# A change to a kernel

A Trainium2 kernel in raw Bass. Each change is traced through the code before it is run; then its result is given, and at the end why.

## The inputs

From the reference program:

~~~python
D_MODEL = 1024
BATCH = 1
SEQ = 256
DEPTH = 2
N_EVEN = (DEPTH + 1) // 2
N_ODD = DEPTH // 2
MEM_LEN = 256
NORM_EPS = 1e-6
MLA_HEADS = 8
MLA_NOPE = 64
MLA_ROPE = 32
MLA_QK = MLA_NOPE + MLA_ROPE
MLA_V = 64
MLA_Q_RANK = 384
MLA_KV_RANK = 256
ROPE_BASE = 10000.0
Q_BLOCK = 128
RW_HEADS = 8
RW_HEAD = 64
RW_DIM = RW_HEADS * RW_HEAD
RW_DECAY_LORA = 64
RW_AAA_LORA = 64
RW_GATE_LORA = 128
RW_LN_EPS = 64e-5
MLA_IN = MLA_Q_RANK + MLA_KV_RANK + MLA_ROPE
RW_IN = 3 * RW_DIM + RW_DECAY_LORA + RW_AAA_LORA + RW_GATE_LORA
EVEN_IN = MLA_IN + RW_IN
EVEN_MIX = MLA_HEADS * MLA_V + RW_DIM
SSM_INNER = 2 * D_MODEL
SSM_HEAD = 64
SSM_HEADS = SSM_INNER // SSM_HEAD
SSM_GROUPS = 4
SSM_STATE = 128
SSM_CONV = 4
SSM_CHUNK = 256
SSM_CONV_DIM = SSM_INNER + 2 * SSM_GROUPS * SSM_STATE
ODD_IN = SSM_INNER + SSM_CONV_DIM + SSM_HEADS
X_HEADS = 4
X_HEAD = 128
X_DIM = X_HEADS * X_HEAD
FFN_HIDDEN = -((-8 * D_MODEL) // (3 * 256)) * 256
EPS = 1e-6
CONV_WIDTH = 4
LRU_BLOCKS = 8
def setup_inputs(seed=0):
    out = dict(first_inputs(seed))
    for name, value in second_inputs(seed + 1).items():
        if name != "x":
            out[name + "_2"] = value
    return out
def setup_inputs(seed=0):
    import zlib
    import numpy as np
    out = dict(_drawn_inputs(seed))
    spreads = {}
    factors = {'mla_q_norm': 3.19,
     'mla_q_hnorm': 3.383,
     'mla_k_hnorm': 4.449,
     'xa_norm_x': 3.919,
     'xa_norm_mem': 2.769,
     'xa_q_hnorm': 3.499,
     'xa_k_hnorm': 3.944,
     'ln_mix_2': 2.69,
     'ln_ffn_2': 2.677,
     'e_lru_b_a_2': 8.0,
     'e_lru_b_i_2': 4.09,
     'e_q_norm_2': 8.0,
     'e_k_norm_2': 8.0,
     'e_sinks_2': 24.368,
     'o_out_norm_2': 21.594}
    for name, (base, spread) in spreads.items():
        noise = np.random.default_rng([zlib.crc32(name.encode()), seed]).standard_normal(out[name].shape)
        drawn = base * np.exp(spread * noise) if base else spread * noise
        out[name] = jnp.asarray(drawn.astype(out[name].dtype))
    for name, factor in factors.items():
        out[name] = (out[name] * factor).astype(out[name].dtype)
    return out
~~~

## The kernel

This version passes the check below. Parts that the changes do not touch are left out, as marked.

~~~python
from contextlib import ExitStack
import numpy as np
import concourse.bass as bass
from concourse import mybir
F32 = mybir.dt.float32
F32R = mybir.dt.float32r
I32 = mybir.dt.int32
U32 = mybir.dt.uint32
ALU = mybir.AluOpType
ACT = mybir.ActivationFunctionType
AX = mybir.AxisListType.X
P = 128
T = 256
TT = T // P
D = 1024
KD = D // P
# ... lines 17 to 56 left out
    at, where = 0, {}
# ... lines 58 to 75 left out
    at, where = 0, {}
# ... lines 77 to 90 left out
        self.new_semaphore, self.engine, self.sem, self.count = new_semaphore, engine, None, 0
    def enter(self, stage):
        self.sem, self.count = self.new_semaphore(f"{stage}_{self.engine}_done"), 0
    def tick(self):
        self.count += 1
        return self.sem, 1
    def at(self):
        return self.sem, self.count
class Bank:
    def __init__(self, ap):
        self.ap, self.free = ap, None
class Slot:
    def __init__(self, ap, low, sem):
        self.ap, self.low, self.sem, self.loads, self.free, self.lent = ap, low, sem, 0, None, False
def build(nc, a, out, stages=None):
    with ExitStack() as ctx:
# ... lines 107 to 130 left out
        psum = ctx.enter_context(nc.psum_tensor("banks", [P, BANKS * BANK], F32))
# ... lines 132 to 142 left out
        def const(name):
            at, n = CONST_AT[name]
            return consts[:, at:at + n]
        ident = const("ident")
        banks = [Bank(psum[:, b * BANK:(b + 1) * BANK]) for b in range(BANKS)]
        turn = [0]
        def take_bank():
            turn[0] += 1
            return banks[(turn[0] - 1) % BANKS]
# ... lines 152 to 160 left out
        def room(cols, dt=F32):
# ... lines 162 to 176 left out
        def room3(n, m):
            return room(n * m).rearrange("p (n m) -> p n m", m=m)
        V, S, M, G = (Lane(new_semaphore, n) for n in ("vector", "scalar", "tensor", "gpsimd"))
        block = ctx.enter_context(nc.Block())
# ... lines 181 to 193 left out
            def _(dve):
                for due in unseen(dve, before):
                    dve.wait_ge(*due)
            @block.scalar
            def _(act):
                for due in unseen(act, before):
                    act.wait_ge(*due)
            @block.tensor
            def _(pe):
                for due in unseen(pe, before):
                    pe.wait_ge(*due)
            @block.gpsimd
            def _(pool):
                for due in unseen(pool, before):
                    pool.wait_ge(*due)
# ... lines 209 to 216 left out
                    def _(sp):
                        sp.dma_start(dst, src, allow_slow_non_contiguous=True).then_inc(self.sem, 16)
                    return dst
                @block.gpsimd
                def _(pool):
                    pool.dma_start(dst, src, allow_slow_non_contiguous=True).then_inc(self.sem, 16)
# ... lines 223 to 238 left out
            def _(sp):
                for due in unseen(sp, slot.free):
                    sp.wait_ge(*due)
                sp.dma_start(view, src.rearrange("(k p) n -> p k n", p=shape3[0])).then_inc(slot.sem, 16)
            slot.loads += 1
            return slot, view, low, (slot.sem, 16 * slot.loads)
        def transpose_tiles(src, n_k, ready, dst, gain=None, gain_ready=None):
            marks = []
            for k0 in range(0, n_k, 2):
# ... lines 248 to 258 left out
                turned = M.at()
# ... lines 260 to 277 left out
        def transpose_split(src, n_k, ready, high, low, gain, gain_ready):
            for k0 in range(0, n_k, 2):
# ... lines 280 to 290 left out
                turned = M.at()
                part = lambda k: bank.ap[:, (k - k0) * T:(k - k0 + 1) * T]
# ... lines 293 to 319 left out
            def _(pool):
                for due in unseen(pool, ready):
                    pool.wait_ge(*due)
                pool.tensor_tensor(x, x, const("minus_half")[:, 0:n], ALU.pow).then_inc(*G.tick())
# ... lines 324 to 337 left out
            def _(dve):
                dve.wait_ge(*summed)
                dve.tensor_scalar(rstd, rstd, 1.0 / n, eps, ALU.mult, ALU.add).then_inc(*V.tick())
            return rstd, reciprocal_root(rstd, TT, V.at())
        def norm_rows(src, n, ready, eps=EPS):
            rstd, have = row_rstd(src, n, ready, eps)
            scaled = room3(TT, n)
# ... lines 345 to 351 left out
        def norm_turned(src, n, ready, dst, gain, gain_ready):
            scaled, have = norm_rows(src, n, ready)
# ... lines 354 to 378 left out
        def split_piece(view, low_view, shape, landed, after=None):
# ... lines 380 to 384 left out
            def _(act):
                for due in unseen(act, landed, piece_free[at], after):
                    act.wait_ge(*due)
                act.copy(high, view).then_inc(*S.tick())
# ... lines 389 to 392 left out
                    def _(dve):
                        dve.wait_ge(*rounded)
                        dve.tensor_tensor(low_view, view, high.bitcast(F32), ALU.subtract).then_inc(*V.tick())
                    return V.at()
                @block.gpsimd
                def _(pool):
                    pool.wait_ge(*rounded)
                    pool.tensor_tensor(low_view, view, high.bitcast(F32), ALU.subtract).then_inc(*G.tick())
# ... lines 401 to 407 left out
        def project_parts(lhs, n_k, w, n_cols, ready, take, first_col=0, after=None, during={}):
# ... lines 409 to 424 left out
            for i, (c0, n, k0, k1) in enumerate(pieces):
                run_ahead(i, len(pieces), split_one, split, parts_ready)
                if k0 == 0:
                    two = [take_bank() for _ in range(TT)]
# ... lines 429 to 446 left out
        def project_few(w, first_col, n, ready, dst):
# ... lines 448 to 451 left out
            bank, bank2 = take_bank(), take_bank()
# ... lines 453 to 462 left out
            def _(act):
                act.wait_ge(*have)
                act.copy(turned_sb[0:n, :], bank.ap[0:n, 0:T]).then_inc(*S.tick())
# ... lines 466 to 477 left out
            def _(dve):
                dve.wait_ge(*have)
                dve.tensor_copy(dst, bank2.ap[:, 0:TT * n].rearrange("p (t n) -> p t n", t=TT)).then_inc(*V.tick())
# ... lines 481 to 488 left out
                    def _(act):
                        act.wait_ge(*mark)
                        act.copy(dst[:, t, c0:c0 + n], ps).then_inc(*S.tick())
                    return S.at()
                @block.vector
                def _(dve):
                    dve.wait_ge(*mark)
                    dve.tensor_copy(dst[:, t, c0:c0 + n], ps).then_inc(*V.tick())
# ... lines 497 to 500 left out
            def _(dve):
                dve.wait_ge(*mark)
                dve.tensor_tensor(h[:, t, c0:c0 + n], h[:, t, c0:c0 + n], ps, ALU.add).then_inc(*V.tick())
# ... lines 504 to 542 left out
        def attention(q, k, v, heads, d, dv, scale, y, ready, mask=None, causal=False, sink=None):
            bufs = [{n: room(512) for n in ("qk", "s", "p", "pt")} for _ in range(2)]
            small4 = [{n: room(TT) for n in ("m", "nm", "sum", "es")} for _ in range(4)]
            copied, weights, inverse, turned_p = {}, {}, {}, {}
            qk_used, p_used, pt_used, sum_used = {}, {}, {}, {}
            def turn_qk(i):
# ... lines 549 to 559 left out
                turned = M.at()
                @block.scalar
                def _(act):
                    for due in unseen(act, turned, qk_used.get(i - 2)):
                        act.wait_ge(*due)
                    act.copy(qk[0:d, :], bank.ap[0:d, :]).then_inc(*S.tick())
# ... lines 566 to 609 left out
            def turn_weights(i):
# ... lines 611 to 631 left out
                turned = M.at()
                p_used[i] = M.at()
                @block.scalar
                def _(act):
                    for due in unseen(act, turned, pt_used.get(i - 2)):
                        act.wait_ge(*due)
                    act.copy(b["pt"], bank.ap).then_inc(*S.tick())
# ... lines 639 to 670 left out
        def invert(groups):
            r4 = lambda ap: ap.rearrange("p (g n) -> p g n", g=4)
            wide = lambda ap: ap.unsqueeze(1).to_broadcast([P, 4, P])
            for g in groups:
                @block.vector
                def _(dve):
                    for due in unseen(dve, g["ready"]):
                        dve.wait_ge(*due)
                    dve.tensor_tensor(r4(g["X"]), r4(g["N"].ap), wide(const("pair")), ALU.mult).then_inc(*V.tick())
                    dve.tensor_tensor(r4(g["XT"]), g["NT"], wide(const("pair_t")), ALU.mult).then_inc(*V.tick())
                    dve.wait_ge(*V.at())
                    dve.tensor_tensor(r4(g["X"]), r4(g["X"]), wide(ident), ALU.add).then_inc(*V.tick())
                    dve.tensor_tensor(r4(g["XT"]), r4(g["XT"]), wide(ident), ALU.add).then_inc(*V.tick())
                g["N"].free = V.at()
                g["have"] = V.at()
            for n, s in enumerate(LEVELS):
                for g in groups:
                    @block.gpsimd
                    def _(pool):
                        for due in unseen(pool, g["ready"], g.get("level_used")):
                            pool.wait_ge(*due)
                        pool.tensor_tensor(r4(g["NL"]), g["NT"], wide(const(f"level{s}")), ALU.mult).then_inc(*G.tick())
# ... lines 693 to 705 left out
                    def _(act):
# ... lines 707 to 709 left out
                        act.copy(g["Y"], bank.ap).then_inc(*S.tick())
# ... lines 711 to 737 left out
        def mla_and_rwkv():
            QR, KVR, RO, NO, HD = 384, 256, 32, 64, 96
            H = 8
            RW = 512
# ... lines 742 to 756 left out
            def _(dve):
                dve.wait_ge(rest_sem, 16)
            @block.scalar
            def _(act):
                act.wait_ge(rest_sem, 16)
            @block.tensor
            def _(pe):
                pe.wait_ge(rest_sem, 16)
            @block.gpsimd
            def _(pool):
                pool.wait_ge(rest_sem, 16)
# ... lines 768 to 780 left out
            def _(dve):
# ... lines 782 to 786 left out
                for t in range(TT):
                    dve.tensor_scalar(ang[:, t, :], const("inv_freq"), posf[:, t:t + 1], None, ALU.mult).then_inc(*V.tick())
# ... lines 789 to 807 left out
            def _(act):
                act.wait_ge(*reduced)
                for x in tables:
                    act.activation(x, x, ACT.Sin).then_inc(*S.tick())
# ... lines 812 to 829 left out
            for half in range(2):
                product = memory_product(0, half, mem_ready[0], shifted)
# ... lines 832 to 837 left out
            def _(pool):
                for due in unseen(pool, kv_have):
                    pool.wait_ge(*due)
                for t in range(TT):
                    pool.tensor_copy(kh[t][:, :, 0:NO], kvh[t][:, :, 0:NO]).then_inc(*G.tick())
                    pool.tensor_copy(kh[t][:, :, NO:HD], proj[:, t, QR + KVR:MI].unsqueeze(1).to_broadcast([P, H, RO])
# ... lines 844 to 847 left out
            for xh in (qh, kh):
                for t in range(TT):
                    cos, sin = (x[:, t, :].unsqueeze(1).to_broadcast([P, H, 16]) for x in tables)
# ... lines 851 to 853 left out
            attention(lambda t, i: qh[t][:, i, :], lambda t, i: kh[t][:, i, :], lambda t, i: kvh[t][:, i, NO:128],
                      H, HD, 64, HD ** -0.5, lambda i: y[:, :, i * 64:(i + 1) * 64], rotated,
                      mask=const("causal"), causal=True)
            rwkv(proj[:, :, MI:IN], y[:, :, RW:2 * RW], keep, loaded, lambda half: memory_product(1, half, mem_ready[1], shifted))
            y_have = both()
            turned = transpose_split(y, KD, y_have, *x_parts, None, None)
            project_parts(x_parts, KD, a["ev_w_out"][0], D, turned, add_to_h, after=y_have)
        def rwkv_load(have, shared):
            RW = 512
            par = Params("rwkv", by_sync=True)
            @block.sync
            def _(sp):
                for due in unseen(sp, have):
                    sp.wait_ge(*due)
# ... lines 868 to 876 left out
        def rwkv_shift(p, have):
# ... lines 878 to 885 left out
            def _(dve):
                for due in unseen(dve, slot.free):
                    dve.wait_ge(*due)
                dve.memset(prev[0:1, 0, :], 0.0).then_inc(*V.tick())
# ... lines 890 to 898 left out
            def write(par, mu):
                @block.vector
                def _(dve):
# ... lines 902 to 907 left out
                    dve.tensor_tensor(prev, prev, mu.unsqueeze(1).to_broadcast([P, TT, wide]), ALU.mult).then_inc(*V.tick())
# ... lines 909 to 912 left out
        def rwkv(p, y, keep, loaded, memory_half):
            RW, H, N = 512, 8, 64
# ... lines 915 to 917 left out
            decay, lr, gate, kk = (room3(TT, RW) for _ in range(4))
# ... lines 919 to 930 left out
            for j, w in enumerate(widths):
                bank = take_bank()
                @block.tensor
                def _(pe):
# ... lines 935 to 937 left out
                    for t in range(TT):
                        last = pe.transpose(bank.ap[0:w, t * P:(t + 1) * P], lora[:, t, j * 64:j * 64 + w], ident)
                    last.then_inc(*M.tick())
                turned = M.at()
                @block.vector
                def _(dve):
                    for due in unseen(dve, shifted):
                        dve.wait_ge(*due)
                    dve.wait_ge(*turned)
                    dve.tensor_copy(lT[0:w, j, :], bank.ap[0:w, 0:T]).then_inc(*V.tick())
                bank.free = V.at()
            turned = V.at()
            for j, (w, dst, bias) in enumerate(((64, decay, rows["rw_w0"]), (64, lr, rows["rw_a0"]), (128, gate, None))):
                wt = w2a2[j] if j < 2 else g2
                for t in range(TT):
                    bank = take_bank()
                    @block.tensor
                    def _(pe):
                        for due in unseen(pe, bank.free):
                            pe.wait_ge(*due)
                        pe.wait_ge(*turned)
# ... lines 959 to 973 left out
            def _(act):
                act.wait_ge(*have)
                act.activation(decay, decay, ACT.Sigmoid).then_inc(*S.tick())
                act.activation(lr, lr, ACT.Sigmoid).then_inc(*S.tick())
# ... lines 978 to 981 left out
            both_tiles = lambda x: x.unsqueeze(1).to_broadcast([P, TT, RW])
            norm = room(TT * H)
            @block.vector
            def _(dve):
                dve.wait_ge(*sig)
                dve.tensor_scalar(decay, decay, -float(np.exp(-0.5)), None, ALU.mult).then_inc(*V.tick())
                dve.tensor_tensor(kk, k, both_tiles(rows["rw_k_k"]), ALU.mult).then_inc(*V.tick())
                dve.wait_ge(*V.at())
                dve.tensor_tensor(scratch, kk, kk, ALU.mult).then_inc(*V.tick())
# ... lines 991 to 994 left out
                dve.tensor_scalar(scratch, lr, 1.0, None, ALU.subtract).then_inc(*V.tick())
# ... lines 996 to 1002 left out
            def _(dve):
                dve.wait_ge(*root)
                dve.tensor_tensor(by_head(kk), by_head(kk), norm.unsqueeze(2).to_broadcast([P, TT * H, N]),
                                  ALU.mult).then_inc(*V.tick())
            have_kk = V.at()
            up, down = room3(TT, RW), room3(TT, RW)
            for t in range(TT):
                bank = take_bank()
                @block.tensor
                def _(pe):
                    for due in unseen(pe, bank.free, log_decay):
                        pe.wait_ge(*due)
                    pe.matmul(bank.ap, const("upto_mid"), decay[:, t, :], start=True, stop=True).then_inc(*M.tick())
                have = M.at()
                @block.scalar
                def _(act):
                    act.wait_ge(*have)
                    act.activation(up[:, t, :], bank.ap, ACT.Exp).then_inc(*S.tick())
                    act.activation(down[:, t, :], bank.ap, ACT.Exp, scale=-1.0).then_inc(*S.tick())
                @block.vector
                def _(dve):
                    for due in unseen(dve, S.at()):
                        dve.wait_ge(*due)
                    dve.wait_ge(*have)
                    dve.tensor_tensor(scratch[:, t, :], bank.ap, decay[:, t, :], ALU.subtract).then_inc(*V.tick())
                bank.free = [V.at(), S.at()]
            excl = V.at()
            @block.scalar
            def _(act):
                act.wait_ge(*excl)
# ... lines 1033 to 1053 stand in the diff
            bonus = room(TT * H)
            rk = room3(TT, RW)
            @block.vector
            def _(dve):
                for due in unseen(dve, log_decay):
                    dve.wait_ge(*due)
                dve.tensor_tensor(rk, r, k, ALU.mult).then_inc(*V.tick())
# ... lines 1061 to 1066 left out
                dve.tensor_tensor(lr, lr, kk, ALU.mult).then_inc(*V.tick())
                dve.wait_ge(*V.at())
                dve.tensor_tensor(lr, lr, down, ALU.mult).then_inc(*V.tick())
                dve.scalar_tensor_tensor(out=kk, in0=kk, scalar=-1.0, in1=scratch, op0=ALU.mult,
                                         op1=ALU.mult).then_inc(*V.tick())
                dve.tensor_tensor(k, k, down, ALU.mult).then_inc(*V.tick())
                dve.tensor_tensor(r, r, up, ALU.mult).then_inc(*V.tick())
# ... lines 1074 to 1165 stand in the diff
                    @block.scalar
                    def _(act):
                        act.wait_ge(*have)
                        act.copy(w["rhs"], bank.ap[:, 0:256]).then_inc(*S.tick())
                    bank.free = S.at()
                    have = S.at()
                    bank = take_bank()
# ... lines 1173 to 1183 left out
                    def _(act):
                        act.wait_ge(*have)
                        act.copy(w["sa"], bank.ap[:, 0:256]).then_inc(*S.tick())
                    bank.free = S.at()
                    have = S.at()
                    bank = take_bank()
                    bank2 = take_bank()
                    @block.tensor
                    def _(pe):
                        for due in unseen(pe, bank.free, bank2.free):
# ... lines 1194 to 1208 stand in the diff
                    have = M.at()
                    idle[g] = M.at()
# ... lines 1211 to 1225 stand in the diff
                    state_ready = V.at()
            out_ready = S.at()
            product = memory_half(1)
            for t in range(TT):
                product(t)()
            yh = [y[:, t, :].rearrange("p (h n) -> p h n", n=N) for t in range(TT)]
            vh = [v[:, t, :].rearrange("p (h n) -> p h n", n=N) for t in range(TT)]
            sv = stats.rearrange("p (t h) -> p t h", t=TT)
            bv = bonus.rearrange("p (t h) -> p t h", t=TT)
            spare = kk
            sh = [spare[:, t, :].rearrange("p (h n) -> p h n", n=N) for t in range(TT)]
            wide = lambda x: x.unsqueeze(2).to_broadcast([P, H, N])
            @block.vector
            def _(dve):
                for due in unseen(dve, out_ready, idle[0], idle[1]):
# ... lines 1241 to 1270 left out
        def project_turned(w, first_col, n_tiles, ready, take):
            behind = []
            for c0 in range(0, n_tiles, 4):
                slot, view, _, landed = load_weights(w[:, first_col + c0 * P:first_col + (c0 + 4) * P], (P, KD, 4 * P))
                for j in range(4):
# ... lines 1276 to 1286 left out
                    behind.append(after_take.pop() if after_take else None)
# ... lines 1288 to 1292 left out
        def project_turned_parts(w, first_col, n_tiles, ready, take):
            behind, split, parts_ready, loaded = [], {}, {}, {}
            def split_one(i):
# ... lines 1296 to 1299 left out
                cols = slice(j * P, (j + 1) * P)
# ... lines 1301 to 1303 left out
            for i in range(n_tiles):
# ... lines 1305 to 1319 left out
                behind.append(after_take.pop() if after_take else None)
# ... lines 1321 to 1360 left out
        def softplus(x, scratch, ready):
# ... lines 1362 to 1371 left out
            def _(act):
                act.wait_ge(*have)
                act.activation(e, e, ACT.Exp, scale=-1.0).then_inc(*S.tick())
            have = S.at()
            @block.vector
            def _(dve):
                dve.wait_ge(*have)
                dve.tensor_scalar(w, e, 1.0, None, ALU.add).then_inc(*V.tick())
            have = V.at()
            @block.scalar
            def _(act):
                act.wait_ge(*have)
                act.activation(lw, w, ACT.Ln).then_inc(*S.tick())
# ... lines 1385 to 1402 left out
        def mamba():
# ... lines 1404 to 1419 left out
            def finish(i, squash, done, free, keep_mark):
# ... lines 1421 to 1425 left out
                def turn():
# ... lines 1427 to 1434 left out
                    turned = M.at()
                    @block.scalar
                    def _(act):
                        act.wait_ge(*turned)
                        act.copy(x[:, :, i * P:(i + 1) * P], bank.ap[:, 0:T].rearrange("p (t n) -> p t n", t=TT)).then_inc(*S.tick())
# ... lines 1440 to 1449 left out
            def step_sizes():
# ... lines 1451 to 1456 left out
                def _(act):
                    act.activation(alog, alog, ACT.Exp).then_inc(*S.tick())
# ... lines 1459 to 1485 left out
            scaled = G.at()
# ... lines 1487 to 1495 left out
            def _(act):
                for due in unseen(act, z_have):
                    act.wait_ge(*due)
                act.activation(z, z, ACT.Silu).then_inc(*S.tick())
            gate_ready = S.at()
            cb = [room(384) for _ in range(GR)]
            for g in range(GR):
# ... lines 1503 to 1511 left out
                def _(act):
                    act.wait_ge(*have)
                    act.copy(cb[g], bank.ap[:, 0:384]).then_inc(*S.tick())
# ... lines 1515 to 1520 left out
            def decays(i):
# ... lines 1522 to 1531 left out
                def _(dve):
# ... lines 1533 to 1535 left out
                    dve.scalar_tensor_tensor(out=seg[b][:, 0:P], in0=bank.ap[:, 0:P], scalar=cum["ap"][:, 0, i:i + 1],
                                             in1=const("after_neg"), op0=ALU.subtract, op1=ALU.add).then_inc(*V.tick())
# ... lines 1538 to 1545 left out
                def _(act):
                    act.wait_ge(*have)
                    act.activation(seg[b], seg[b], ACT.Exp).then_inc(*S.tick())
# ... lines 1549 to 1606 left out
            def _(dve):
                dve.wait_ge(*summed)
                dve.tensor_scalar(r, r, 1.0 / 512, EPS, ALU.mult, ALU.add).then_inc(*V.tick())
            root = reciprocal_root(r, TT * GR, V.at())
            @block.vector
            def _(dve):
                dve.wait_ge(*root)
                dve.tensor_tensor(y8, y8, r.unsqueeze(2).to_broadcast([P, TT * GR, 512]), ALU.mult).then_inc(*V.tick())
# ... lines 1615 to 1617 left out
            turned = transpose_split(y, 16, have, *yT, g_out, None)
            project_parts(yT, 16, a["od_w_out"][0], D, turned, add_to_h, after=have)
        def cumulate(x, n, ready):
# ... lines 1621 to 1632 left out
            def _(dve):
                dve.wait_ge(*have)
                dve.tensor_copy(cum, bank.ap[:, 0:2 * n].rearrange("p (t n) -> p t n", t=TT)).then_inc(*V.tick())
            bank.free = V.at()
            copied = V.at()
# ... lines 1638 to 1648 left out
            def _(dve):
                dve.wait_ge(*have)
                dve.tensor_copy(cumT[0:n, :], bank.ap[0:n, 0:T]).then_inc(*V.tick())
            bank.free = V.at()
            return {"ap": cumT, "ready": V.at()}, {"ap": cum, "ready": copied}
        def cross(layer):
# ... lines 1655 to 1674 left out
            turned = transpose_tiles(y, 4, have, yT)
# ... lines 1676 to 1678 left out
        def memory_once():
# ... lines 1680 to 1685 left out
            def _(dve):
                dve.wait_ge(*have)
                for t in range(TT):
                    dve.tensor_scalar(mem[:, t, :], mem[:, t, :], rstd[:, t:t + 1], None, ALU.mult).then_inc(*V.tick())
            scaled = V.at()
            for k0 in range(0, KD, 2):
# ... lines 1692 to 1701 left out
                turned = M.at()
                part = lambda k: bank.ap[:, (k - k0) * T:(k - k0 + 1) * T]
# ... lines 1704 to 1742 left out
        def swiglu(stage, gain, src, n_pairs):
# ... lines 1744 to 1750 left out
            scaled, scaled_ready = norm_rows(h, D, None)
# ... lines 1752 to 1897 left out
        def experts_by_tile():
# ... lines 1899 to 1917 left out
            def _(dve):
                dve.wait_ge(*have)
                for t in range(TT):
                    dve.tensor_scalar(rows[:, t, :], h[:, t, :], rstd[:, t:t + 1], None, ALU.mult).then_inc(*V.tick())
            normed = transpose_tiles(rows, KD, V.at(), xT, g_col, params_landed)
            @block.vector
            def _(dve):
                dve.wait_ge(*normed)
                dve.wait_ge(*par_row.landed())
                dve.tensor_tensor(rows, rows, g_row.unsqueeze(1).to_broadcast([P, TT, D]), ALU.mult).then_inc(*V.tick())
# ... lines 1928 to 1957 left out
            def _(act):
                act.wait_ge(*have)
                act.activation(w2, w2, ACT.Exp).then_inc(*S.tick())
# ... lines 1961 to 2063 left out
            SLOTS_HERE = 7
# ... lines 2065 to 2082 left out
            def _(sp):
                for due in unseen(sp, ring_before, before_moe):
                    sp.wait_ge(*due)
                def body(i, first):
                    e = sp.value_load(expert_row[0:1, bass.ds(i, 1)], min_val=0, max_val=E - 1)
                    for u in range(HALVES):
                        p, c = pieces[u // 2]
                        part, s = u % 2, u % SLOTS_HERE
# ... lines 2091 to 2105 left out
            def _(pe):
# ... lines 2107 to 2113 left out
                def combine_products(i):
                    pe.wait_ge(sems["y_done"], i + 1)
                    for n in range(4):
                        t, half = n // 2, n % 2
# ... lines 2118 to 2275 left out
        def lru_and_window():
# ... lines 2277 to 2285 left out
            def _(dve):
                dve.memset(blocks_a, 0.0).then_inc(*V.tick())
                dve.memset(blocks_i, 0.0).then_inc(*V.tick())
            zeroed = V.at()
            @block.gpsimd
            def _(pool):
                pool.wait_ge(*zeroed)
# ... lines 2293 to 2299 left out
            def _(dve):
                dve.wait_ge(*params_landed)
                dve.tensor_scalar(lam, lam, -1.0, None, ALU.mult).then_inc(*V.tick())
# ... lines 2303 to 2312 left out
            HK = H + KVH
            scratch = room(HK * N).rearrange("p (n m) -> p n m", m=N)
            halves = [room(HK * 32).rearrange("p (n m) -> p n m", m=32) for _ in range(2)]
# ... lines 2316 to 2328 left out
                def _(act):
                    act.wait_ge(*mark)
                    act.activation(gate[:, i, :], ps, ACT.Gelu_apprx_tanh).then_inc(*S.tick())
# ... lines 2332 to 2383 left out
            def _(act):
                act.wait_ge(*have)
                act.activation(root, root, ACT.Sqrt).then_inc(*S.tick())
# ... lines 2387 to 2402 left out
            turned = transpose_tiles(y, 4, have, yT[:, NT4:KD, :])
            project(yT, KD, a["e_w_out_2"][0], D, [turned, lru_ready], add_to_h)
        def deltanet():
# ... lines 2406 to 2418 left out
            def finish(i, squash, done, free, keep_mark):
                ready = squash(done, [free, normed])
                def turn():
# ... lines 2422 to 2429 left out
                    turned = M.at()
                    @block.scalar
                    def _(act):
                        act.wait_ge(*turned)
                        act.copy(qkv[:, :, i * P:(i + 1) * P], bank.ap[:, 0:T].rearrange("p (t n) -> p t n", t=TT)).then_inc(*S.tick())
# ... lines 2435 to 2470 left out
                def _(act):
                    act.wait_ge(*mark)
                    act.activation(gab[:, t, c0:c0 + n], ps, ACT.Silu).then_inc(*S.tick())
# ... lines 2474 to 2496 left out
            turned = transpose_tiles(qk, 16, [qk_done, conv_used], qkT)
# ... lines 2498 to 2517 left out
            def _(act):
                act.wait_ge(*have)
                act.activation(grow, cum, ACT.Exp).then_inc(*S.tick())
                act.activation(to_end, to_end, ACT.Exp).then_inc(*S.tick())
# ... lines 2522 to 2535 left out
            def _(dve):
                dve.wait_ge(*have)
                dve.tensor_copy(cumT[0:H, :], bank.ap[0:H, 0:T]).then_inc(*V.tick())
                dve.tensor_copy(betaT[0:H, :], bank.ap[0:H, T:2 * T]).then_inc(*V.tick())
# ... lines 2540 to 2552 left out
            state = room(H * N)
            state_ready = None
            names = ("X", "XT", "Y", "NL", "NT", "QK", "DT", "DS", "rhs", "new")
            work = [{n: room(512) for n in names} for _ in range(2)]
            idle = [None, None]
            r4 = lambda ap: ap.rearrange("p (g n) -> p g n", g=4)
            for t in range(TT):
                tok = slice(t * P, (t + 1) * P)
                groups = []
# ... lines 2562 to 2587 left out
                    def _(act):
                        act.wait_ge(*have)
                        act.activation(w["DT"], w["DT"], ACT.Exp).then_inc(*S.tick())
# ... lines 2591 to 2617 left out
                        dve.scalar_tensor_tensor(out=w["NT"], in0=bk.ap, scalar=-1.0, in1=w["DS"], op0=ALU.mult,
                                                 op1=ALU.mult).then_inc(*V.tick())
                        dve.tensor_tensor(w["QK"], bq.ap, w["DT"], ALU.mult).then_inc(*V.tick())
                        dve.wait_ge(*V.at())
                        dve.tensor_tensor(w["NT"], w["NT"], bb.ap, ALU.mult).then_inc(*V.tick())
# ... lines 2623 to 2729 left out
            def _(dve):
                for due in unseen(dve, V.at(), gate_have):
                    dve.wait_ge(*due)
                dve.tensor_tensor(y, y, gab[:, :, 0:W], ALU.mult).then_inc(*V.tick())
            y_have = V.at()
            turned = transpose_split(y, KD, y_have, *x_parts, None, None)
# ... lines 2736 to 2741 left out
        def _(sp):
            sp.dma_start(h, a["x"][0].rearrange("(t p) d -> p t d", p=P)).then_inc(x_sem, 16)
            sp.dma_start(consts[:, CONSTANTS.shape[1] - 16:], a["constants"][:, CONSTANTS.shape[1] - 16:]).then_inc(const_sem, 16)
            sp.dma_start(consts[:, 0:FIRST], a["constants"][:, 0:FIRST]).then_inc(const_sem, 16)
# ... lines 2746 to 2754 left out
        def _(dve):
            dve.wait_ge(const_sem, 32)
            dve.wait_ge(x_sem, 16)
        @block.scalar
        def _(act):
            act.wait_ge(x_sem, 16)
        @block.tensor
        def _(pe):
            pe.wait_ge(const_sem, 32)
        @block.gpsimd
        def _(pool):
            pool.wait_ge(const_sem, 32)
# ... lines 2767 to 2794 left out
        last = [lane.at() for lane in (V, S, M, G) if lane.count]
# ... lines 2796 to 2806 left out
    columns, rows = laid_out_params(inputs)
# ... lines 2808 to 2817 left out
~~~

## The check

Each version is built for the chip and then run in the instruction-level simulator with its race detector on. The run must end, and the outputs must be finite and agree with the reference within bounds. A version can fail by a data race, a semaphore race, a deadlock, NaN or inf, wrong values, a read of memory that it has not written, or a refusal by the build. The simulator fills memory that was never written with NaN and refuses most reads of bytes that still belong to an earlier tile.

## Change 1, to the kernel above

~~~diff
--- before.py
+++ after.py
@@ -1033,21 +1033,21 @@
                 act.activation(scratch, scratch, ACT.Exp).then_inc(*S.tick())
             powers = S.at()
             bank = take_bank()
-            carry = room(H)
+            carry = room(H // 2)
             @block.tensor
             def _(pe):
                 for due in unseen(pe, bank.free, log_decay):
                     pe.wait_ge(*due)
-                for i in range(H):
-                    c = slice(i * N, (i + 1) * N)
-                    pe.matmul(bank.ap[0:N, i:i + 1], decay[:, 0, c], const("halves")[:, 1:2], start=True, stop=False)
-                    last = pe.matmul(bank.ap[0:N, i:i + 1], decay[:, 1, c], const("halves")[:, 0:1], start=False, stop=True)
+                for i in range(H // 2):
+                    c = slice(i * P, (i + 1) * P)
+                    pe.matmul(bank.ap[:, i:i + 1], decay[:, 0, c], const("halves")[:, 1:2], start=True, stop=False)
+                    last = pe.matmul(bank.ap[:, i:i + 1], decay[:, 1, c], const("halves")[:, 0:1], start=False, stop=True)
                 last.then_inc(*M.tick())
             have = M.at()
             @block.scalar
             def _(act):
                 act.wait_ge(*have)
-                act.activation(carry[0:N, :], bank.ap[0:N, 0:H], ACT.Exp).then_inc(*S.tick())
+                act.activation(carry, bank.ap[:, 0:H // 2], ACT.Exp).then_inc(*S.tick())
             bank.free = S.at()
             carried = S.at()
             product(1)()
@@ -1074,92 +1074,101 @@
             scaled = V.at()
             top[0] = base
             keep_small = room(TT * H)
-            small2 = room(H)
+            small2 = room(H // 2)
             @block.vector
             def _(dve):
                 for due in unseen(dve, scaled, carried):
                     dve.wait_ge(*due)
-                dve.tensor_copy(small2[0:N, :], carry[0:N, :]).then_inc(*V.tick())
+                dve.tensor_copy(small2, carry).then_inc(*V.tick())
                 dve.tensor_copy(keep_small, bonus).then_inc(*V.tick())
             bonus, carry = keep_small, small2
             scaled = V.at()
             stats = room(TT * H)
-            state = room(H * N)
+            state = room(H // 2 * N)
             state_ready = None
             names = ("X", "XT", "Y", "NL")
             homes = (xT_sb, dead_rows)
-            work = [{n: homes[g][:, j * 512:(j + 1) * 512] for j, n in enumerate(names)} | {"turned": room(4 * 512), "TTm": room(4 * 512), "rhs": room(256),
+            work = [{n: homes[g][:, j * 512:(j + 1) * 512] for j, n in enumerate(names)} | {"TTm": room(4 * 512), "rhs": room(256),
                                                       "sa": room(256)} for g in range(2)]
+            tv = room3(H // 2, 512)
             idle = [None, None]
+            half = [slice(g * N, g * N + N) for g in range(2)]
+            head = lambda g, j: slice((2 * j + g) * N, (2 * j + g + 1) * N)
+            by_side = y.rearrange("p t (j s n) -> p t s j n", s=2, n=N)
             for t in range(TT):
-                groups = []
-                for g in range(2):
-                    w = work[g]
-                    heads = range(4 * g, 4 * g + 4)
-                    tv = w["turned"].rearrange("p (h n) -> p h n", h=4)
-                    mv = w["TTm"].rearrange("p (h n) -> p h n", h=4)
-                    for j, i in enumerate(heads):
-                        c = slice(i * N, (i + 1) * N)
-                        bank = take_bank()
-                        @block.tensor
-                        def _(pe):
-                            for due in unseen(pe, bank.free, scaled):
-                                pe.wait_ge(*due)
-                            for m, x in enumerate((lr, k, kk, r)):
-                                last = pe.transpose(bank.ap[0:N, m * P:(m + 1) * P], x[:, t, c], ident)
-                            last.then_inc(*M.tick())
-                        turned = M.at()
-                        @block.scalar
-                        def _(act):
-                            for due in unseen(act, turned, idle[g], scaled):
-                                act.wait_ge(*due)
-                            act.copy(tv[0:N, j, :], bank.ap[0:N, :]).then_inc(*S.tick())
-                        bank.free = S.at()
-                        copied = S.at()
-                        bank = take_bank()
-                        @block.tensor
-                        def _(pe):
-                            for due in unseen(pe, bank.free):
-                                pe.wait_ge(*due)
-                            pe.wait_ge(*copied)
-                            pe.matmul(bank.ap[:, 0:256], tv[0:N, j, 0:P], tv[0:N, j, 256:512], start=True, stop=True)
-                            pe.matmul(bank.ap[:, 256:512], tv[0:N, j, P:256], tv[0:N, j, 256:512], start=True,
+                groups = [dict(work[g], mv=work[g]["TTm"].rearrange("p (h n) -> p h n", h=4)) for g in range(2)]
+                copied = []
+                def turn_pair(i):
+                    c = slice(i * P, (i + 1) * P)
+                    bank = take_bank()
+                    @block.tensor
+                    def _(pe):
+                        for due in unseen(pe, bank.free, scaled):
+                            pe.wait_ge(*due)
+                        for m, x in enumerate((lr, k, kk, r)):
+                            last = pe.transpose(bank.ap[:, m * P:(m + 1) * P], x[:, t, c], ident)
+                        last.then_inc(*M.tick())
+                    turned = M.at()
+                    @block.scalar
+                    def _(act):
+                        for due in unseen(act, turned, idle[0], idle[1], scaled):
+                            act.wait_ge(*due)
+                        act.copy(tv[:, i, :], bank.ap).then_inc(*S.tick())
+                    bank.free = S.at()
+                    copied.append(S.at())
+                def pair_scores(i):
+                    one = [tv[half[g], i, :] for g in range(2)]
+                    two = [take_bank() for g in range(2)]
+                    @block.tensor
+                    def _(pe):
+                        for due in unseen(pe, two[0].free, two[1].free, copied[i]):
+                            pe.wait_ge(*due)
+                        for g in range(2):
+                            pe.matmul(two[g].ap[:, 0:256], one[g][:, 0:P], one[g][:, 256:512], start=True, stop=True)
+                        for g in range(2):
+                            pe.matmul(two[g].ap[:, 256:512], one[g][:, P:256], one[g][:, 256:512], start=True,
                                       stop=True).then_inc(*M.tick())
-                        have = M.at()
+                    have = M.at()
+                    for g in range(2):
                         @block.vector
                         def _(dve):
                             for due in unseen(dve, have, idle[g]):
                                 dve.wait_ge(*due)
-                            dve.tensor_tensor(mv[:, j, :], bank.ap, const("quad"), ALU.mult).then_inc(*V.tick())
-                        bank.free = V.at()
-                    groups.append(dict(w, NT=mv[:, :, 0:P], masked=V.at(), copied=copied, tv=tv, mv=mv))
-                for w in groups:
-                    w["N"] = bank = take_bank()
-                    tv = w["tv"]
-                    @block.tensor
-                    def _(pe):
-                        for due in unseen(pe, bank.free, w["copied"]):
-                            pe.wait_ge(*due)
-                        for j in range(4):
-                            last = pe.matmul(bank.ap[:, j * P:(j + 1) * P], tv[0:N, j, 256:384], tv[0:N, j, 0:P],
+                            dve.tensor_tensor(groups[g]["mv"][:, i, :], two[g].ap, const("quad"), ALU.mult).then_inc(*V.tick())
+                        two[g].free = groups[g]["masked"] = V.at()
+                turn_pair(0)
+                for i in range(H // 2):
+                    if i + 1 < H // 2:
+                        turn_pair(i + 1)
+                    pair_scores(i)
+                two = [take_bank() for g in range(2)]
+                @block.tensor
+                def _(pe):
+                    for due in unseen(pe, two[0].free, two[1].free):
+                        pe.wait_ge(*due)
+                    for j in range(4):
+                        for g in range(2):
+                            last = pe.matmul(two[g].ap[:, j * P:(j + 1) * P], tv[half[g], j, 256:384], tv[half[g], j, 0:P],
                                              start=True, stop=True)
-                        last.then_inc(*M.tick())
+                            if j == 3:
+                                last.then_inc(*M.tick())
+                for g, w in enumerate(groups):
+                    w["NT"], w["N"] = w["mv"][:, :, 0:P], two[g]
                     w["ready"] = [w["masked"], M.at()]
                 invert(groups)
                 for g, w in enumerate(groups):
-                    tv, mv = w["tv"], w["mv"]
-                    hv = slice(4 * g * N, 4 * (g + 1) * N)
+                    mv = w["mv"]
+                    old = lambda j: state[half[g], j * N:(j + 1) * N]
                     bank = take_bank()
                     @block.tensor
                     def _(pe):
                         for due in unseen(pe, bank.free, w["have"], state_ready):
                             pe.wait_ge(*due)
                         for j in range(4):
-                            c = slice((4 * g + j) * N, (4 * g + j + 1) * N)
-                            last = pe.matmul(bank.ap[:, j * N:(j + 1) * N], mv[:, j, 256:384], v[:, t, c],
+                            last = pe.matmul(bank.ap[:, j * N:(j + 1) * N], mv[:, j, 256:384], v[:, t, head(g, j)],
                                              start=True, stop=(t == 0))
                             if t:
-                                last = pe.matmul(bank.ap[:, j * N:(j + 1) * N], tv[0:N, j, 256:384], state[0:N, c],
+                                last = pe.matmul(bank.ap[:, j * N:(j + 1) * N], tv[half[g], j, 256:384], old(j),
                                                  start=False, stop=True)
                         last.then_inc(*M.tick())
                     have = M.at()
@@ -1194,15 +1203,15 @@
                             pe.wait_ge(*due)
                         pe.wait_ge(*have)
                         for j in range(4):
-                            c = slice((4 * g + j) * N, (4 * g + j + 1) * N)
+                            c = head(g, j)
                             sa = w["sa"][:, j * N:(j + 1) * N]
                             o = bank.ap[:, j * N:(j + 1) * N]
                             pe.matmul(o, mv[:, j, P:256], sa, start=True, stop=False)
                             last = pe.matmul(o, mv[:, j, 384:512], v[:, t, c], start=False, stop=(t == 0))
                             if t:
-                                last = pe.matmul(o, tv[0:N, j, 384:512], state[0:N, c], start=False, stop=True)
+                                last = pe.matmul(o, tv[half[g], j, 384:512], old(j), start=False, stop=True)
                             else:
-                                o = bank2.ap[0:N, j * N:(j + 1) * N]
+                                o = bank2.ap[half[g], j * N:(j + 1) * N]
                                 pe.matmul(o, lr[:, t, c], sa, start=True, stop=False)
                                 last = pe.matmul(o, k[:, t, c], v[:, t, c], start=False, stop=True)
                         last.then_inc(*M.tick())
@@ -1211,15 +1220,15 @@
                     @block.scalar
                     def _(act):
                         act.wait_ge(*have)
-                        act.copy(y[:, t, hv], bank.ap[:, 0:256]).then_inc(*S.tick())
+                        act.copy(by_side[:, t, g], bank.ap[:, 0:256].rearrange("p (j n) -> p j n", n=N)).then_inc(*S.tick())
                     bank.free = S.at()
                     if t == 0:
                         @block.vector
                         def _(dve):
                             dve.wait_ge(*have)
-                            dve.tensor_tensor(state[0:N, hv].rearrange("p (h n) -> p h n", h=4),
-                                              bank2.ap[0:N, 0:256].rearrange("p (h n) -> p h n", h=4),
-                                              carry[0:N, 4 * g:4 * g + 4].unsqueeze(2).to_broadcast([N, 4, N]),
+                            dve.tensor_tensor(state[half[g], :].rearrange("p (h n) -> p h n", h=4),
+                                              bank2.ap[half[g], 0:256].rearrange("p (h n) -> p h n", h=4),
+                                              carry[half[g], :].unsqueeze(2).to_broadcast([N, 4, N]),
                                               ALU.mult).then_inc(*V.tick())
                         bank2.free = V.at()
                 if t == 0:
~~~

### Trace

1. The diff hunk by hunk.
   - Carry: `room(H)` becomes `room(H // 2)`. The matmuls run over 4 pairs of 128 channels into all 128 partitions of `bank.ap[:, i:i+1]`, and the Exp covers `[P, 4]`.
   - Small copies and rooms: `small2` is 4 wide and `state` is 256 wide. The two `turned` rooms become one `tv` of `[P, 4, 512]`. `half`, `head` and `by_side` are new.
   - Turn and scores: `turn_pair(i)` fills `tv[:, i, :]`, and `pair_scores(i)` writes two banks, masked into each group's `mv`.
   - N: two banks, matmuls alternating between partitions 0:64 and 64:128.
   - State stage: rhs and output matmuls use `head(g, j)`, `tv[half[g], ...]` and `old(j)`. The state update lands in `bank2.ap[half[g], ...]`.
   - Output: ACT writes `by_side[:, t, g]`, and DVE scales `state[half[g], :]` by `carry[half[g], :]`.

2. Carry. For i=0, `c` is 0:128, so output partitions 0:64 hold head 0 and 64:128 hold head 1. For i=3, `c` is 384:512, which is heads 6 and 7. Column j, half g is thus head 2j+g. Each column is opened with `start=True, stop=False` and closed before the next opens. A later start clears the bank's written bits, but the closed columns keep their data. The Exp reads `bank.ap[:, 0:4]`, all written, after `have`. Shapes are `[128,4]` on both sides.

3. Does the shrunk `small2` read anything unwritten? `tensor_copy(small2, carry)` reads `[P,4]` written in full by the Exp, with `carried` waited. Where `base` lies is left out. `carry, bonus` are rebound to the copies, and `scaled` is then retaken as `V.at()`. Any later DVE read of `carry` follows a wait on a PE mark, and PE waited on `scaled`, so the DVE read-after-write is fenced by a semaphore.

4. Rooms. Removed: 2·2048 columns of `turned`, 256 of `state` and a few small ones. Added: 2048 for `tv`. The total shrinks, so no space question arises. `tv` now lies in reused memory. Who touched it before? Its first writer is ACT, after `unseen(act, turned, idle[0], idle[1], scaled)`, and `scaled` follows the DVE's last scaling operations and `carried`. The first writer of `mv` is DVE after `have`, itself behind PE's wait on `scaled`.

5. `turn_pair(0)`. Four transposes take `x[:, 0, 0:128]` and write `[128,128]` blocks at columns 0, 128, 256 and 384, one full bank. Each input is 128 by 128. ACT copies all of `bank.ap` to `tv[:, 0, :]`. Partitions 0:64 then hold head 0 and 64:128 head 1, with lr, k, kk, r in order. At i=3 the heads are 6 and 7. All of `tv` is written before N or the state stage reads it.

6. `pair_scores(i)`. Issue order is turn 0, turn 1, scores 0, turn 2, scores 1, turn 3, scores 2, scores 3. `copied[i]` is present each time: at scores 0 the list has two entries, and at scores 3 it has four. PE waits for `copied[i]` before reading `tv`. For g=1 both operands begin at partition 64 with K=64. The Trainium skill's TensorE page allows row positions 0/32/64/96 and sets them from the operands' start partitions. Both operands agree.

7. Could the two row tiles collide in PSUM? The skill's PSUM page says different row tiles may not write one bank together. The order is g=0 into `two[0]`, g=1 into `two[1]`, then each again. Rows 0:64 only write `two[0]`, and rows 64:128 only write `two[1]`. `take_bank` twice gives neighbours in rotation, hence distinct banks. The hazard is absent here.

8. Increments. The second-half matmuls each tick M, so the count rises by 2 and `have = M.at()` is the higher. The TensorE page says matmuls complete in program order, so the higher value covers all four matmuls. DVE waits on it before reading either bank, so no read overlaps a PE write. `two[g].free` and `masked` are the mark of that group's own DVE operation. The g=1 mask comes later on DVE, but nothing takes the g=0 mark for it.

9. N stage. PE waits on the two banks' free marks. `copied[3]` is not named, but scores 3 on the same queue already waited on it, and scores 0 to 2 covered the others. j=0 to 3 write 128 columns each with `start=True, stop=True`. Both j=3 matmuls tick, and `w["ready"]` for both groups takes the final `M.at()`. `two[0]` is fed by rows 0:64 only and `two[1]` by rows 64:128 only. `N` and `NT` are set before `invert(groups)`, as are `ready` and the work rooms. Parts of `invert` are left out. `deltanet`'s `names` list has no `turned`, and none of the printed lines of `invert` uses `tv` or `copied`.

10. State stage, t=0. For g=1, j=2, `head` gives 5·64:6·64, and `mv[:, 2]` of group 1 came from `tv[64:128, 2]`, which is head 5. Operands match. `bank2.ap[64:128, 128:192]` is written with K=128 and M=64: column position 64, legal. lr.T times `sa`, then k.T times v, closes before j=3 starts, so clearing bits in quadrants 2 and 3 loses nothing. The y bank is a different bank.

11. The DVE update for g=1 reads PSUM at partition 64 and `carry[64:128, :]` broadcast to `[64,4,64]`, and writes `state[64:128, :]` viewed as `[64,4,64]`. There is only one SBUF tensor input, so the differing-quadrants rule on two SBUF inputs does not apply. One input is from PSUM, as permitted. Column j of carry is head 2j+1, matching column block j of state.

12. State stage, t=1. `state_ready = V.at()` is taken after both groups, so PE sees both halves written. `old(j)` is `state[64:128, j*64:(j+1)*64]`, rhs K=64 against lhsT `tv[64:128, j, 256:384]`. It accumulates on a K=128 matmul in the same bank. Could these count as two row tiles writing one bank at once? The K=128 matmul occupies all rows, including 64:128, so the two share row groups and are not disjoint concurrent tiles. Accumulation order is the queue's. This closes by geometry, though it is the least ordinary access.

13. Late binding. `old` and `half[g]` use the current `g`, and the block bodies tick before `M.at()` is read outside, so bodies run at definition. `turn_pair` uses the current `t`.

14. Reuse at t=1. ACT overwrites the shared `tv` and so must wait for both groups: `idle[0], idle[1]` are both named, each an M mark after the last output matmul. `mv` is rewritten after `idle[g]`. The t=1 transposes read lr, k, kk and r, which the diff leaves unwritten in the loop.

15. Output. `by_side[:, t, g]` is `[P,4,64]` with j stepping 128 columns, so head 2j+g lands at (2j+g)·64. For g=0, t=0 these are heads 0, 2, 4, 6; g=1 fills 1, 3, 5, 7. The source view is `[P,4,64]`. All 512 columns are written before `out_ready`. The later code views `y` and `v` as `(h n)`, in natural order, which agrees. `bonus` was untouched by the regrouping.

16. Banks and deadlock. The turn bank is freed by ACT in its own body, score banks by DVE, and N banks in `invert`. PE's turn i+1 comes before scores i and depends on nothing produced by scores i, so no cycle forms. `hv` is gone; lines 1173 to 1183 are left out, and no printed line still needs it.

17. Weighing. Head permutation, partition halves, carry columns, marks and reuse all agree. The riskiest new access is the K=64 accumulation from partitions 64:128 of `tv` and `state`. It is closed by full-partition `act.copy(tv[:, i, :], bank.ap)`, the DVE write to `state[half[g], :]` and the `state_ready` wait. A small risk remains in the omitted lines and in strict treatment of row positions. The forecast is a pass.

Verdict before the run: it passes the check (chance of passing: 86 in 100).

### Result

The version passed the check. It also gave the right result on a Trainium2 chip.

## Why change 1 passed

A near version failed with a data race:

~~~text
PsumBankConflict: PSUM bank conflict (core 0): PE WRITE(banks) and the earlier PE WRITE(banks) both use PSUM bank 3, partitions 0-31, and nothing orders them: the earlier instruction is PE instruction #509 and engine PE is only synchronized with PE instructions through #500. PSUM collision: two Tensor Engine matmuls from different row tiles (stationary operands at SBUF partitions 0 and 64, tiling mode 64x128) write the same PSUM bank quadrant (partitions 0-127 and 0-127) without ordering. The PE array runs different row tiles of one tiling mode concurrently; on trn2 this is NRT error 1004 (PSUM_COLLISION) at 4 or more fp32 columns per matmul and silently wrong sums at 1-2 columns.
[cut]
~~~

From that version to this one (the hunks that bear on the fault; 3 others are left out):

~~~diff
--- before.py
+++ after.py
@@ -1089,14 +1089,16 @@
             names = ("X", "XT", "Y", "NL")
             homes = (xT_sb, dead_rows)
-            work = [{n: homes[g][:, j * 512:(j + 1) * 512] for j, n in enumerate(names)} | {"turned": room(2 * 512), "TTm": room(4 * 512), "rhs": room(256),
+            work = [{n: homes[g][:, j * 512:(j + 1) * 512] for j, n in enumerate(names)} | {"TTm": room(4 * 512), "rhs": room(256),
                                                       "sa": room(256)} for g in range(2)]
+            tv = room3(H // 2, 512)
             idle = [None, None]
-            side = lambda i: slice(i % 2 * N, i % 2 * N + N)
+            half = [slice(g * N, g * N + N) for g in range(2)]
+            head = lambda g, j: slice((2 * j + g) * N, (2 * j + g + 1) * N)
+            by_side = y.rearrange("p t (j s n) -> p t s j n", s=2, n=N)
             for t in range(TT):
-                groups = [dict(work[g], tv=work[g]["turned"].rearrange("p (h n) -> p h n", h=2),
-                               mv=work[g]["TTm"].rearrange("p (h n) -> p h n", h=4)) for g in range(2)]
+                groups = [dict(work[g], mv=work[g]["TTm"].rearrange("p (h n) -> p h n", h=4)) for g in range(2)]
                 copied = []
                 def turn_pair(i):
-                    w, c = groups[i // 2], slice(i * P, (i + 1) * P)
+                    c = slice(i * P, (i + 1) * P)
                     bank = take_bank()
                     @block.tensor
@@ -1110,29 +1112,29 @@
                     @block.scalar
                     def _(act):
-                        for due in unseen(act, turned, idle[i // 2], scaled):
+                        for due in unseen(act, turned, idle[0], idle[1], scaled):
                             act.wait_ge(*due)
-                        act.copy(w["tv"][:, i % 2, :], bank.ap).then_inc(*S.tick())
+                        act.copy(tv[:, i, :], bank.ap).then_inc(*S.tick())
                     bank.free = S.at()
                     copied.append(S.at())
                 def pair_scores(i):
-                    w = groups[i // 2]
-                    for j in (i % 2 * 2, i % 2 * 2 + 1):
-                        one = w["tv"][side(j), i % 2, :]
-                        bank = take_bank()
-                        @block.tensor
-                        def _(pe):
-                            for due in unseen(pe, bank.free, copied[i]):
-                                pe.wait_ge(*due)
-                            pe.matmul(bank.ap[:, 0:256], one[:, 0:P], one[:, 256:512], start=True, stop=True)
-                            pe.matmul(bank.ap[:, 256:512], one[:, P:256], one[:, 256:512], start=True,
+                    one = [tv[half[g], i, :] for g in range(2)]
+                    two = [take_bank() for g in range(2)]
+                    @block.tensor
+                    def _(pe):
+                        for due in unseen(pe, two[0].free, two[1].free, copied[i]):
+                            pe.wait_ge(*due)
+                        for g in range(2):
+                            pe.matmul(two[g].ap[:, 0:256], one[g][:, 0:P], one[g][:, 256:512], start=True, stop=True)
+                        for g in range(2):
+                            pe.matmul(two[g].ap[:, 256:512], one[g][:, P:256], one[g][:, 256:512], start=True,
                                       stop=True).then_inc(*M.tick())
-                        have = M.at()
+                    have = M.at()
+                    for g in range(2):
                         @block.vector
                         def _(dve):
-                            for due in unseen(dve, have, idle[i // 2]):
+                            for due in unseen(dve, have, idle[g]):
                                 dve.wait_ge(*due)
-                            dve.tensor_tensor(w["mv"][:, j, :], bank.ap, const("quad"), ALU.mult).then_inc(*V.tick())
-                        bank.free = V.at()
-                    w["masked"] = V.at()
+                            dve.tensor_tensor(groups[g]["mv"][:, i, :], two[g].ap, const("quad"), ALU.mult).then_inc(*V.tick())
+                        two[g].free = groups[g]["masked"] = V.at()
                 turn_pair(0)
                 for i in range(H // 2):
@@ -1140,22 +1142,22 @@
                         turn_pair(i + 1)
                     pair_scores(i)
+                two = [take_bank() for g in range(2)]
+                @block.tensor
+                def _(pe):
+                    for due in unseen(pe, two[0].free, two[1].free):
+                        pe.wait_ge(*due)
+                    for j in range(4):
+                        for g in range(2):
+                            last = pe.matmul(two[g].ap[:, j * P:(j + 1) * P], tv[half[g], j, 256:384], tv[half[g], j, 0:P],
+                                             start=True, stop=True)
+                            if j == 3:
+                                last.then_inc(*M.tick())
                 for g, w in enumerate(groups):
-                    w["NT"] = w["mv"][:, :, 0:P]
-                    w["N"] = bank = take_bank()
-                    @block.tensor
-                    def _(pe):
-                        for due in unseen(pe, bank.free, copied[2 * g + 1]):
-                            pe.wait_ge(*due)
-                        for j in range(4):
-                            one = w["tv"][side(j), j // 2, :]
-                            last = pe.matmul(bank.ap[:, j * P:(j + 1) * P], one[:, 256:384], one[:, 0:P],
-                                             start=True, stop=True)
-                        last.then_inc(*M.tick())
+                    w["NT"], w["N"] = w["mv"][:, :, 0:P], two[g]
                     w["ready"] = [w["masked"], M.at()]
                 invert(groups)
                 for g, w in enumerate(groups):
-                    tv, mv = w["tv"], w["mv"]
-                    hv = slice(4 * g * N, 4 * (g + 1) * N)
-                    old = lambda j: state[side(j), (2 * g + j // 2) * N:(2 * g + j // 2 + 1) * N]
+                    mv = w["mv"]
+                    old = lambda j: state[half[g], j * N:(j + 1) * N]
                     bank = take_bank()
                     @block.tensor
@@ -1164,9 +1166,8 @@
                             pe.wait_ge(*due)
                         for j in range(4):
-                            c = slice((4 * g + j) * N, (4 * g + j + 1) * N)
-                            last = pe.matmul(bank.ap[:, j * N:(j + 1) * N], mv[:, j, 256:384], v[:, t, c],
+                            last = pe.matmul(bank.ap[:, j * N:(j + 1) * N], mv[:, j, 256:384], v[:, t, head(g, j)],
                                              start=True, stop=(t == 0))
                             if t:
-                                last = pe.matmul(bank.ap[:, j * N:(j + 1) * N], tv[side(j), j // 2, 256:384], old(j),
+                                last = pe.matmul(bank.ap[:, j * N:(j + 1) * N], tv[half[g], j, 256:384], old(j),
                                                  start=False, stop=True)
                         last.then_inc(*M.tick())
@@ -1209,10 +1210,9 @@
                             last = pe.matmul(o, mv[:, j, 384:512], v[:, t, c], start=False, stop=(t == 0))
                             if t:
-                                last = pe.matmul(o, tv[side(j), j // 2, 384:512], old(j), start=False, stop=True)
-                        for jp in range(0 if t else 2):
-                            c = slice((2 * g + jp) * P, (2 * g + jp + 1) * P)
-                            o = bank2.ap[:, jp * P:(jp + 1) * P]
-                            pe.matmul(o, lr[:, t, c], w["sa"][:, jp * P:(jp + 1) * P], start=True, stop=False)
-                            last = pe.matmul(o, k[:, t, c], v[:, t, c], start=False, stop=True)
+                                last = pe.matmul(o, tv[half[g], j, 384:512], old(j), start=False, stop=True)
+                            else:
+                                o = bank2.ap[half[g], j * N:(j + 1) * N]
+                                pe.matmul(o, lr[:, t, c], sa, start=True, stop=False)
+                                last = pe.matmul(o, k[:, t, c], v[:, t, c], start=False, stop=True)
                         last.then_inc(*M.tick())
                     have = M.at()
~~~

The easiest break was the N stage. Heads now sit in both partition halves of `tv`, so K=64 matmuls use stationary operands starting at partition 0 and at partition 64. The skill's PSUM page and the message give the rule: matmuls from different row tiles of one tiling mode must not write one PSUM bank quadrant unordered, because the PE array runs those tiles concurrently.

This version holds because a group is a partition half. In the N stage `tv[half[g], j, 256:384]` goes only to `two[g].ap[:, j * P:(j + 1) * P]`, so rows 0:64 fill one bank and rows 64:128 another. The `two[g]` score banks follow the same split.

In the near version, `one = w["tv"][side(j), j // 2, :]` alternated halves as j went 0, 1, 2, 3, while all four matmuls wrote one `bank`. That fits the reported partitions 0 and 64, tiling mode 64x128 and output partitions 0-127. The message names no line; the N loop is the likely pair, being the first place where both halves share a bank. Its t=1 terms with `tv[side(j), j // 2, 256:384]` also mixed halves in one bank, but with K=128 matmuls in between. Here `tv[half[g], ...]` with `old(j)` keeps each group's K=64 terms in one row tile.

The trace in hindsight. The forecast was right. Steps 7 and 9 decided it: they name the row-tile rule and show rows 0:64 feeding only `two[0]` and rows 64:128 only `two[1]`.

Step 12 closes the mixed K=128 and K=64 accumulation through shared rows; the clearer facts are that K=128 and K=64 matmuls are in different tiling modes and that all K=64 terms of one group come from one half. Its doubt is settled by the checker's pass and, separately, by the right result on the chip. Steps 3, 9 and 16 lean partly on left-out lines: where `base` lies, the rest of `invert`, and a possible use of `hv`. The pass leaves no fault there that the check meets.

To carry over. When small-K matmuls are moved onto both partition halves, list for every PSUM bank the start partition of each stationary operand that writes it, and check that unordered writes to one bank quadrant in one tiling mode all come from one row tile.
